# Starting credits of the loop semaphores moved into separate blocks, and the first y and x loads of the output projection moved to the Pool queue

A Trainium2 kernel in raw Bass, reviewed for correctness before it was run.

## The reference

~~~python
import math
import jax
import jax.numpy as jnp
from jax import lax
import numpy as np
D_MODEL = 1024
BATCH = 1
SEQ = 1024
DEPTH = 2
GRID_W = 64
CTX_LEN = 256
N_MIXERS = 2
WIDTH = D_MODEL
NA_HEADS = 16
NA_HEAD_DIM = WIDTH // NA_HEADS
NA_WIN_R = 8
NA_WIN_C = 16
DIFF_HEADS = 8
DIFF_HEAD_DIM = WIDTH // (2 * DIFF_HEADS)
Q_BLOCK = 128
ROPE_BASE = 10000.0
LN_EPS = 1e-5
DEEPNORM_ALPHA = (2.0 * DEPTH) ** 0.25
DEEPNORM_BETA = (8.0 * DEPTH) ** -0.25
N_NA_LAYERS = (DEPTH + 1) // 2
N_DIFF_LAYERS = DEPTH // 2
kernel_name = 'hybrid_natten_diffattn_dit'
def _layer_norm(x, g, b):
    xf = x.astype(jnp.float32)
    mu = jnp.mean(xf, axis=-1, keepdims=True)
    var = jnp.mean(jnp.square(xf - mu), axis=-1, keepdims=True)
    return ((xf - mu) * lax.rsqrt(var + LN_EPS)).astype(x.dtype) * g + b
def _rms_norm(x, g):
    xf = x.astype(jnp.float32)
    ms = jnp.mean(jnp.square(xf), axis=-1, keepdims=True)
    return (xf * lax.rsqrt(ms + LN_EPS)).astype(x.dtype) * g
def _modulation(cond, w_mod, b_mod):
    m = jax.nn.silu(cond) @ w_mod + b_mod
    return jnp.split(m, 3, axis=-1)
def _split_heads(t, n_heads):
    b, n, _ = t.shape
    return t.reshape(b, n, n_heads, -1).transpose(0, 2, 1, 3)
def _merge_heads(t):
    b, h, n, d = t.shape
    return t.transpose(0, 2, 1, 3).reshape(b, n, h * d)
def _softmax_attend(q, k, v, scale):
    s = jnp.einsum('bhqd,bhkd->bhqk', q, k).astype(jnp.float32) * scale
    p = jax.nn.softmax(s, axis=-1).astype(v.dtype)
    return jnp.einsum('bhqk,bhkd->bhqd', p, v)
def _axial_rope_tables(n_tok):
    t = jnp.arange(n_tok, dtype=jnp.int32)
    pos = jnp.stack([t // GRID_W, t % GRID_W], axis=-1).astype(jnp.float32)
    n_freq = DIFF_HEAD_DIM // 4
    inv_freq = ROPE_BASE ** (-jnp.arange(n_freq, dtype=jnp.float32) / n_freq)
    ang = pos[:, :, None] * inv_freq
    return jnp.cos(ang), jnp.sin(ang)
def _apply_axial_rope(x, cos, sin):
    shp = x.shape
    xr = x.reshape(shp[:-1] + (2, 2, shp[-1] // 4))
    x1, x2 = xr[..., 0, :], xr[..., 1, :]
    cos = cos.astype(x.dtype)
    sin = sin.astype(x.dtype)
    out = jnp.stack([x1 * cos - x2 * sin, x2 * cos + x1 * sin], axis=-2)
    return out.reshape(shp)
def _na_mixer(q, k, v, qc, kc, vc, rpb, need_ctx):
    q, k, v = _split_heads(q, NA_HEADS), _split_heads(k, NA_HEADS), _split_heads(v, NA_HEADS)
    kc, vc = _split_heads(kc, NA_HEADS), _split_heads(vc, NA_HEADS)
    b, h, n, d = q.shape
    rows = n // GRID_W
    kr = min(NA_WIN_R, rows)
    n_win = kr * NA_WIN_C
    scale = d ** -0.5
    kg = k.reshape(b, h, rows, GRID_W, d)
    vg = v.reshape(b, h, rows, GRID_W, d)
    q_rows = jnp.moveaxis(q.reshape(b, h, rows, GRID_W, d), 2, 0)
    r_idx = jnp.arange(rows, dtype=jnp.int32)
    row_start = jnp.clip(r_idx - kr // 2, 0, rows - kr)
    w_idx = jnp.arange(GRID_W, dtype=jnp.int32)
    col_start = jnp.clip(w_idx - NA_WIN_C // 2, 0, GRID_W - NA_WIN_C)
    col_idx = col_start[:, None] + jnp.arange(NA_WIN_C, dtype=jnp.int32)
    rpb_cols = rpb[:, :, col_idx - w_idx[:, None] + NA_WIN_C - 1]
    def row_block(args):
        q_r, r, r0 = args
        k_win = lax.dynamic_slice_in_dim(kg, r0, kr, axis=2)[:, :, :, col_idx, :]
        v_win = lax.dynamic_slice_in_dim(vg, r0, kr, axis=2)[:, :, :, col_idx, :]
        bias = rpb_cols[:, r0 + jnp.arange(kr, dtype=jnp.int32) - r + NA_WIN_R - 1]
        s_loc = (jnp.einsum('bhwd,bhiwjd->bhwij', q_r, k_win).astype(jnp.float32) * scale
                 + bias.transpose(0, 2, 1, 3).astype(jnp.float32))
        s_ctx = jnp.einsum('bhwd,bhcd->bhwc', q_r, kc).astype(jnp.float32) * scale
        s = jnp.concatenate([s_loc.reshape(b, h, GRID_W, n_win), s_ctx], axis=-1)
        p = jax.nn.softmax(s, axis=-1).astype(v.dtype)
        p_loc = p[..., :n_win].reshape(b, h, GRID_W, kr, NA_WIN_C)
        return (jnp.einsum('bhwij,bhiwjd->bhwd', p_loc, v_win)
                + jnp.einsum('bhwc,bhcd->bhwd', p[..., n_win:], vc))
    y = lax.map(row_block, (q_rows, r_idx, row_start))
    y = jnp.moveaxis(y, 0, 2).reshape(b, h, n, d)
    y_ctx = None
    if need_ctx:
        y_ctx = _merge_heads(_softmax_attend(_split_heads(qc, NA_HEADS), kc, vc, scale))
    return _merge_heads(y), y_ctx
def _diff_heads(t):
    b, n, _ = t.shape
    return t.reshape(b, n, DIFF_HEADS, 2, DIFF_HEAD_DIM).transpose(0, 2, 3, 1, 4)
def _diff_core(q, k, v, lam, scale):
    s = jnp.einsum('bhmqd,bhmkd->bhmqk', q, k).astype(jnp.float32) * scale
    p = jax.nn.softmax(s, axis=-1)
    a = (p[:, :, 0] - lam * p[:, :, 1]).astype(v.dtype)
    return jnp.einsum('bhqk,bhkv->bhqv', a, v)
def _diff_mixer(q, k, v, qc, kc, vc, lam_params, subln_g, lambda_init, cos, sin, need_ctx):
    scale = DIFF_HEAD_DIM ** -0.5
    lp = lam_params.astype(jnp.float32)
    lam = jnp.exp(jnp.sum(lp[0] * lp[1])) - jnp.exp(jnp.sum(lp[2] * lp[3])) + lambda_init
    q = _apply_axial_rope(_diff_heads(q), cos, sin)
    k = _apply_axial_rope(_diff_heads(k), cos, sin)
    v = _split_heads(v, DIFF_HEADS)
    kc = _diff_heads(kc)
    vc = _split_heads(vc, DIFF_HEADS)
    k_all = jnp.concatenate([k, kc], axis=3)
    v_all = jnp.concatenate([v, vc], axis=2)
    b, h, _, n, d = q.shape
    nb = n // Q_BLOCK
    q_blocks = jnp.moveaxis(q.reshape(b, h, 2, nb, Q_BLOCK, d), 3, 0)
    y = lax.map(lambda qb: _diff_core(qb, k_all, v_all, lam, scale), q_blocks)
    y = jnp.moveaxis(y, 0, 2).reshape(b, h, n, 2 * d)
    def finish(t):
        return _merge_heads(_rms_norm(t, subln_g) * (1.0 - lambda_init))
    y_ctx = None
    if need_ctx:
        y_ctx = finish(_diff_core(_diff_heads(qc), kc, vc, lam, scale))
    return finish(y), y_ctx
def setup_inputs(seed: int = 0) -> dict:
    key = jax.random.key(seed)
    ks = jax.random.split(key, 13)
    f32 = jnp.float32
    x = jax.random.normal(ks[0], (BATCH, SEQ, D_MODEL), f32)
    c = jax.random.normal(ks[1], (BATCH, D_MODEL), f32)
    ctx = jax.random.normal(ks[2], (BATCH, CTX_LEN, D_MODEL), f32)
    c_ctx = jax.random.normal(ks[3], (D_MODEL,), f32)
    w_mod = jax.random.normal(ks[4], (DEPTH, D_MODEL, 3 * D_MODEL), f32) * (0.5 * D_MODEL ** -0.5)
    b_mod = 0.02 * jax.random.normal(ks[5], (DEPTH, 3 * D_MODEL), f32)
    w_in = jax.random.normal(ks[6], (DEPTH, D_MODEL, 4 * WIDTH), f32) * (D_MODEL ** -0.5)
    w_out = jax.random.normal(ks[7], (DEPTH, WIDTH, D_MODEL), f32) * (WIDTH ** -0.5 * DEEPNORM_BETA)
    ln_g = 1.0 + 0.02 * jax.random.normal(ks[8], (DEPTH, D_MODEL), f32)
    ln_b = 0.02 * jax.random.normal(ks[9], (DEPTH, D_MODEL), f32)
    na_rpb = 0.1 * jax.random.normal(ks[10], (N_NA_LAYERS, NA_HEADS, 2 * NA_WIN_R - 1, 2 * NA_WIN_C - 1), f32)
    diff_lambda = 0.1 * jax.random.normal(ks[11], (N_DIFF_LAYERS, 4, DIFF_HEAD_DIM), f32)
    diff_subln_g = 1.0 + 0.02 * jax.random.normal(ks[12], (N_DIFF_LAYERS, 2 * DIFF_HEAD_DIM), f32)
    return {'x': x, 'c': c, 'ctx': ctx, 'c_ctx': c_ctx, 'w_mod': w_mod, 'b_mod': b_mod,
            'w_in': w_in, 'w_out': w_out, 'ln_g': ln_g, 'ln_b': ln_b, 'na_rpb': na_rpb,
            'diff_lambda': diff_lambda, 'diff_subln_g': diff_subln_g}
def reference(x, c, ctx, c_ctx, w_mod, b_mod, w_in, w_out, ln_g, ln_b, na_rpb, diff_lambda, diff_subln_g):
    cos, sin = _axial_rope_tables(x.shape[1])
    for l in range(DEPTH):
        need_ctx = l < DEPTH - 1
        sh, sc, g = _modulation(c, w_mod[l], b_mod[l])
        sh, sc, g = sh[:, None, :], sc[:, None, :], g[:, None, :]
        shc, scc, gc = _modulation(c_ctx, w_mod[l], b_mod[l])
        h = x * (1.0 + sc) + sh
        hc = ctx * (1.0 + scc) + shc
        q, k, v, z = jnp.split(h @ w_in[l], 4, axis=-1)
        if need_ctx:
            qc, kc, vc, zc = jnp.split(hc @ w_in[l], 4, axis=-1)
        else:
            kc, vc = jnp.split(hc @ w_in[l][:, WIDTH:3 * WIDTH], 2, axis=-1)
            qc, zc = None, None
        if l % N_MIXERS == 0:
            y, yc = _na_mixer(q, k, v, qc, kc, vc, na_rpb[l // N_MIXERS], need_ctx)
        else:
            lambda_init = 0.8 - 0.6 * math.exp(-0.3 * l)
            y, yc = _diff_mixer(q, k, v, qc, kc, vc, diff_lambda[l // N_MIXERS], diff_subln_g[l // N_MIXERS],
                                lambda_init, cos, sin, need_ctx)
        out = (y * jax.nn.silu(z)) @ w_out[l]
        x_new = _layer_norm(DEEPNORM_ALPHA * x + (1.0 + g) * out, ln_g[l], ln_b[l])
        if need_ctx:
            out_c = (yc * jax.nn.silu(zc)) @ w_out[l]
            ctx = _layer_norm(DEEPNORM_ALPHA * ctx + (1.0 + gc) * out_c, ln_g[l], ln_b[l])
        x = x_new
    return x
_drawn_inputs = setup_inputs
def setup_inputs(seed=0):
    import zlib
    import numpy as np
    out = dict(_drawn_inputs(seed))
    spreads = {}
    factors = {'b_mod': 4.179, 'na_rpb': 22.377, 'diff_lambda': 4.286, 'diff_subln_g': 31.224}
    for name, (base, spread) in spreads.items():
        noise = np.random.default_rng([zlib.crc32(name.encode()), seed]).standard_normal(out[name].shape)
        drawn = base * np.exp(spread * noise) if base else spread * noise
        out[name] = jnp.asarray(drawn.astype(out[name].dtype))
    for name, factor in factors.items():
        out[name] = (out[name] * factor).astype(out[name].dtype)
    return out
~~~

## The kernel before

This version failed with a semaphore race:

~~~text
SemaphoreRace: DVE (I-1394) waits for semaphore $109 p0_w_hi >= 2, which can be met by Activation (I-789) (incremented it to 1), SP (I-517) (incremented it to 2) and also by Activation (I-789) (incremented it to 1), Activation (I-791) (incremented it to 3): on hardware the wait may pass after either.
~~~

Parts that the change does not touch are left out, as marked.

~~~python
import math
from contextlib import ExitStack
import concourse.bass as bass
import numpy as np
from concourse import mybir
P = 128
D = 1024
SEQ = 1024
CTX = 256
TOK = SEQ + CTX
KT = D // P
NCH = D // P
LAT_TILES, CTX_TILES = SEQ // P, CTX // P
TOK_TILES = LAT_TILES + CTX_TILES
DEPTH = 2
GRID_W = 64
ROWS = SEQ // GRID_W
WIN_R, WIN_C = 8, 16
HEADS = 16
HD = 64
PAD = 63 - (WIN_C - 1)
RPB_W = 2 * WIN_C - 1 + 2 * PAD
RPB_H = 2 * WIN_R - 1
SLOTS = RPB_H - 1
INNER = WIN_R + 1
EPS = 1e-5
ALPHA = (2.0 * DEPTH) ** 0.25
LAMBDA_INIT = 0.8 - 0.6 * math.exp(-0.3 * 1)
SCALE = HD ** -0.5
NEG = -1e30
F32 = mybir.dt.float32
F32R = mybir.dt.float32r
ALU = mybir.AluOpType
ACT = mybir.ActivationFunctionType
AX = mybir.AxisListType.X
GROUPS = [(0, 512), (512, 512), (1024, 256)]
BLOCKS = [2 * D, D, 0, 3 * D]
SWAP16 = [i ^ 16 for i in range(32)]
CREDIT = 1
ROW_PAD = P
AHEAD = 4
def f(ap):
    return ap.bitcast(F32)
class Memory:
    def __init__(self, nc, stack):
        def sb(name, shape, dt=F32):
            return stack.enter_context(nc.sbuf_tensor(name, shape, dt))
# ... lines 48 to 72 left out
        self.psum = stack.enter_context(nc.psum_tensor("acc", [P, 8, 512], F32))
# ... lines 74 to 79 left out
def modulation(nc, m, stack, w_mod, cond_in, b_cols_in, lam_in, sub_in, ident_in, rpb, toeplitz, bands, tile_loads):
    sem = lambda n: stack.enter_context(nc.semaphore("m_" + n))
    slots = [m.w_raw[:, i, :, :].rearrange("p k n -> p (k n)") for i in range(2)] + \
            [b[:, 0:D] for b in (m.k_raw, m.gate, m.y)] + [m.v[:, 0:KT, :].rearrange("p k n -> p (k n)")]
    NS = len(slots)
    PIECES = KT * 2
# ... lines 86 to 93 left out
    sums = m.stats[:, 0:4]
    with nc.Block() as block:
        @block.sync
        def _(sp):
            sp.dma_start(m.cond[:, :, :], cond_in).then_inc(small_in, 16)
# ... lines 99 to 106 left out
        @block.gpsimd
        def _(pool):
            pool.dma_start(lam, rows_broadcast(lam_in, 4 * HD)).then_inc(lam_loaded, 16)
            pool.dma_start(m.sub_gain[:, :], sub_in).then_inc(lam_loaded, 16)
            for h in range(2):
                expand_band(pool, rpb, toeplitz, h, bands)
        @block.scalar
        def _(act):
# ... lines 115 to 152 left out
        def _(pe):
# ... lines 154 to 166 left out
            mm.then_inc(turned, 1)
def expand_band(pool, rpb, toeplitz, h, bands):
    src = rpb[h, :, 63:127]
    pool.dma_start(toeplitz[h].rearrange("w d j -> d w j"),
                   bass.AP(src.tensor, src.offset, [[RPB_W, RPB_H], [-1, GRID_W], [1, GRID_W]])).then_inc(bands, 16)
class LateModulation:
    AHEAD = 3
    def __init__(self, nc, m, stack, w_mod, mod_rows):
        self.nc, self.m, self.w_mod, self.mod_rows = nc, m, w_mod, mod_rows
        sem = lambda n: stack.enter_context(nc.semaphore("x_" + n))
# ... lines 177 to 180 left out
        self.summed, self.reduced, self.row_ready, self.row_stored = sem("summed"), sem("reduced"), sem("row"), sem("stored")
        self.counters = self.loaded + [self.summed, self.reduced, self.row_ready, self.row_stored]
        self.per_slot = [3, 3, 2]
    def load(self, sp, c, u):
# ... lines 185 to 200 left out
                ins = self.nc.vector.tensor_scalar(self.acc[cnd], x, coef, None, ALU.mult)
            else:
                if cnd == 0:
                    v.wait_ge(self.summed, CREDIT + c * 2 * KT + 2 * u)
                ins = self.nc.vector.scalar_tensor_tensor(self.acc[cnd], x, coef, self.acc[cnd], ALU.mult, ALU.add)
            ins.then_inc(self.summed, 1)
    def reduce(self, pe, c):
        pe.wait_ge(self.summed, CREDIT + c * 2 * KT + 2 * KT)
        for cnd in range(2):
            mm = self.nc.tensor.matmul(self.m.psum[0:2, 7, :], self.m.pick[:, cnd, :], self.acc[cnd],
                                       start=(cnd == 0), stop=(cnd == 1))
        mm.then_inc(self.reduced, 1)
    def take_row(self, act, c):
        act.wait_ge(self.row_stored, CREDIT + c * 16)
        act.wait_ge(self.reduced, CREDIT + c * 1 + 1)
        self.nc.scalar.activation(self.row, self.m.psum[0:2, 7, :], ACT.Copy, scale=0.5).then_inc(self.row_ready, 1)
    def store_row(self, sp, c):
        sp.wait_ge(self.row_ready, CREDIT + c * 1 + 1)
        sp.dma_start(self.mod_rows[:, bass.ds(c * 512 + ROW_PAD, 512)], self.row).then_inc(self.row_stored, 16)
def token_buffers(m, l):
    wide = lambda t, n: [t[:, i * D:(i + 1) * D] for i in range(n)]
    pt = m.pt[:, :, :].rearrange("p a n -> p (a n)")
    if l == 0:
        return wide(m.big, 5) + wide(m.aux, 4) + wide(pt, 1)
    v = m.v[:, 0:KT, :].rearrange("p k n -> p (k n)")
    return [m.k_raw[:, 0:D], m.gate[:, 0:D], m.y[:, 0:D], v] + wide(pt, 2) + wide(m.big, 4)
EARLY_TILES = [9, 6]
TOKEN_TILES = [range(0, 4), range(4, 8), range(8, 10)]
def send_for_tokens(sp, m, l, rows, loaded, tiles):
    for t in tiles:
        sp.dma_start(token_buffers(m, l)[t], rows(t)).then_inc(loaded[t // 4], 16)
def load_tokens(nc, m, stack, l, p, rows, loaded):
    sem = lambda n: stack.enter_context(nc.semaphore(f"t{l}_" + n))
    turned, modulated, hi_done, lo_done = sem("turned"), sem("modulated"), sem("hi"), sem("lo")
    TILES = TOKEN_TILES
    buf = token_buffers(m, l)
    tmp = [m.extra_prob[:, i * 512:(i + 1) * 512] for i in range(2)]
    steps = [(g, k) for g in range(3) for k in range(KT)]
    with nc.Block() as block:
        @block.sync
        def _(sp):
            send_for_tokens(sp, m, l, rows, loaded, range(EARLY_TILES[l], TOK_TILES))
            p.load(sp, 0, 0)
            p.load(sp, 0, 1)
        @block.tensor
        def _(pe):
            for n, (g, k) in enumerate(steps):
                if k == 0:
                    pe.wait_ge(loaded[g], 16 * len(TILES[g]))
                if n >= 4:
                    pe.wait_ge(modulated, n - 3)
                for i in range(len(TILES[g])):
                    mm = nc.tensor.transpose(m.psum[:, n % 4, i * P:(i + 1) * P], buf[4 * g + i][:, k * P:(k + 1) * P],
                                             m.ident[:, :])
                mm.then_inc(turned, 1)
        @block.scalar
        def _(act):
            for n, (g, k) in enumerate(steps):
                w = GROUPS[g][1]
                cnd = g // 2
                act.wait_ge(turned, n + 1)
                if n >= 2:
                    act.wait_ge(lo_done, n - 1)
                nc.scalar.activation(tmp[n % 2][:, 0:w], m.bank(n % 4, w), ACT.Identity,
                                     scale=m.mod_cols[:, l, cnd, KT + k:KT + k + 1],
                                     bias=m.mod_cols[:, l, cnd, k:k + 1]).then_inc(modulated, 1)
        @block.vector
        def _(v):
            for n, (g, k) in enumerate(steps):
                t0, w = GROUPS[g]
                v.wait_ge(modulated, n + 1)
                nc.vector.tensor_copy(m.h_hi[:, k, t0:t0 + w], tmp[n % 2][:, 0:w]).then_inc(hi_done, 1)
                v.wait_ge(hi_done, n + 1)
                nc.vector.tensor_tensor(m.h_lo[:, k, t0:t0 + w], tmp[n % 2][:, 0:w], f(m.h_hi[:, k, t0:t0 + w]),
                                        ALU.subtract).then_inc(lo_done, 1)
class Projection:
    def __init__(self, nc, m, stack, l, w_in, rotary):
        self.counters = []
        def sem(n):
            self.counters.append(stack.enter_context(nc.semaphore(f"p{l}_" + n)))
            return self.counters[-1]
        self.nc, self.m, self.w_in, self.l, self.rotary = nc, m, w_in, l, rotary
        self.w_loaded = [sem("w_loaded0"), sem("w_loaded1")]
        self.w_hi, self.w_split, self.proj = sem("w_hi"), sem("w_split"), sem("proj")
        self.evac, self.gate_done = sem("evac"), sem("gate_done")
        self.tanh_done = sem("tanh")
        self.v_turned, self.v_ready = sem("v_turned"), sem("v_ready")
        self.k_own, self.k_ready, self.q_ready = sem("k_own"), sem("k_ready"), sem("q_ready")
        if rotary:
            self.rot_shuffled, self.rot_scaled, self.dve = sem("rot_shuffled"), sem("rot_scaled"), sem("rot_dve")
        self.k_hi, self.q_hi = sem("k_hi"), sem("q_hi")
        lat_only = l == DEPTH - 1
        self.q_groups = 2 if lat_only else 3
        self.q_cols = SEQ if lat_only else TOK
        sizes = [3, 3, self.q_groups, self.q_groups]
        self.cum = [sum(sizes[:b + 1]) for b in range(4)]
        self.G = self.cum[-1]
        self.groups = [(b, g) for b in range(4) for g in range(sizes[b])]
        self.gate_groups = list(range(self.cum[2], self.G))
        self.early_gate = self.gate_groups[:-1]
    def give_credit(self, sp, counters):
        for s in self.counters + counters:
            sp.sem_inc(s, CREDIT)
    def load(self, sp, c, b):
        col = c * P + (BLOCKS[b % 4] + b // 4 * P)
        src = self.w_in[self.l].rearrange("(k p) n -> p k n", p=P)[:, :, bass.ds(col, P)]
        sp.dma_start(self.m.w_raw[:, b % 2, :, :], src).then_inc(self.w_loaded[b % 2], 16)
    def load_second(self, sp):
        for b in (2, 3):
            sp.wait_ge(self.w_split, CREDIT + (b - 1))
            self.load(sp, 0, b)
    def load_next(self, sp, c, blocks=(4, 5, 6, 7)):
        for b in blocks:
            sp.wait_ge(self.w_split, CREDIT + c * 4 + (b - 1))
            self.load(sp, c, b)
    def split_hi_part(self, act, c, b):
        act.wait_ge(self.w_loaded[b % 2], CREDIT + c * 32 + 16 * (b // 2 + 1))
        if b >= 2:
            act.wait_ge(self.proj, CREDIT + c * self.G + ([0] + self.cum)[b - 1])
        self.nc.scalar.activation(self.m.w_hi[:, b % 2, :, :], self.m.w_raw[:, b % 2, :, :], ACT.Copy)\
            .then_inc(self.w_hi, 1)
    def split_lo_part(self, v, c, b):
        v.wait_ge(self.w_hi, CREDIT + c * 4 + (b + 1))
        self.nc.vector.tensor_tensor(self.m.w_lo[:, b % 2, :, :], self.m.w_raw[:, b % 2, :, :],
                                     f(self.m.w_hi[:, b % 2, :, :]), ALU.subtract).then_inc(self.w_split, 1)
    def bank_of(self, j):
        return j % 4 if j < self.cum[2] else 8 - self.G + j
    def product(self, pe, c, j):
        nc, m = self.nc, self.m
        b, g = self.groups[j]
        t0, w = GROUPS[g]
        if g == 0:
            pe.wait_ge(self.w_split, CREDIT + c * 4 + (b + 1))
        if AHEAD <= j < self.cum[2]:
            pe.wait_ge(self.evac, CREDIT + c * self.cum[2] + (j - 3))
        for k in range(KT):
            for i, (wt, ht) in enumerate(((m.w_hi, m.h_hi), (m.w_hi, m.h_lo), (m.w_lo, m.h_hi))):
                mm = nc.tensor.matmul(m.bank(self.bank_of(j), w), wt[:, b % 2, k, :], ht[:, k, t0:t0 + w],
                                      start=(k == 0 and i == 0), stop=(k == KT - 1 and i == 2))
# ... lines 340 to 423 left out
    def rotate(self, v, c, x, block, g):
# ... lines 425 to 433 left out
        v.wait_ge(self.dve, CREDIT + c * 8 + (2 * turn + 2))
    def scale_partner(self, pool, c):
        for turn in range(4):
            a, n = GROUPS[turn % 2]
            rot, sin = self.m.big[:, a:a + n], self.m.aux[:, SEQ + a:SEQ + a + n]
            pool.wait_ge(self.rot_shuffled, CREDIT + c * 4 + (turn + 1))
            self.nc.gpsimd.tensor_tensor(rot, rot, sin, ALU.mult).then_inc(self.rot_scaled, 1)
    def split_k(self, v, c):
# ... lines 442 to 483 left out
class OutWeights:
    def __init__(self, nc, m, stack, l, w_out):
        self.nc, self.m, self.l, self.w_out = nc, m, l, w_out
        sem = lambda n: stack.enter_context(nc.semaphore(f"w{l}_" + n))
# ... lines 488 to 505 left out
def each_chunk(engine, chunk):
    with engine.Fori(0, NCH - 1) as c:
        chunk(c, False)
    chunk(NCH - 1, True)
class Item:
    def __init__(self, head, qt):
        self.head, self.qt = head, qt
        self.local = qt < LAT_TILES
        self.rows = 0
        if self.local:
            r = 2 * qt
            start = [min(max(x - WIN_R // 2, 0), ROWS - WIN_R) for x in (r, r + 1)]
            self.k0 = start[0]
            self.rows = start[1] + WIN_R - start[0]
            self.slot = self.k0 - r + WIN_R - 2
        self.width = CTX + self.rows * GRID_W
        tiles = [LAT_TILES + i for i in range(CTX_TILES)]
        if self.local:
            tiles += [self.k0 // 2 + i for i in range((self.rows + 1) // 2)]
        self.key_tiles = tiles
        self.y_group = head * 3 + qt // 4
def neighbourhood(nc, m, stack, p, out_w, rpb, toeplitz, bands, masks_in, w_mod, mod_rows, y_out):
    l = 0
    counters = []
    def sem(n):
        counters.append(stack.enter_context(nc.semaphore("n_" + n)))
        return counters[-1]
    masks_loaded = stack.enter_context(nc.semaphore("n_masks"))
    bias_loaded, bias_ready, bias_tmp = sem("bias_loaded"), sem("bias_ready"), sem("bias_tmp")
    s_done, raw_max, max_done = sem("s_done"), sem("raw_max"), sem("max_done")
    exp_done, recip_done, p_ready = sem("exp_done"), sem("recip"), sem("p_ready")
    turned, pt_ready, av_done, y_ready, y_stored = sem("turned"), sem("pt_ready"), sem("av_done"), sem("y_ready"), sem("y_stored")
    pad_set = stack.enter_context(nc.semaphore("n_pad"))
    late = LateModulation(nc, m, stack, w_mod, mod_rows)
    counters += late.counters
    items = [Item(h, qt) for h in range(2) for qt in range(TOK_TILES)]
    NI = len(items)
    NL = sum(it.local for it in items)
    WMAX = CTX + (INNER + 1) * GRID_W
    PB = 4
    prob = m.big[:, 0:PB * WMAX].rearrange("p (b n) -> p b n", b=PB)
    mask_w = SLOTS * GRID_W
    inner_w = INNER * GRID_W
    mask = m.aux[:, 0:mask_w + inner_w]
    mask_all, mask_inner = mask[:, 0:mask_w], mask[:, mask_w:]
    bias = m.aux[:, 1536:1536 + 2 * mask_w].rearrange("p (h n) -> p h n", h=2)
    bias_inner = m.aux[:, 1536 + 2 * mask_w:1536 + 2 * (mask_w + inner_w)].rearrange("p (h n) -> p h n", h=2)
    turns = [(i, a, min(4, len(it.key_tiles) - a)) for i, it in enumerate(items) for a in range(0, len(it.key_tiles), 4)]
    of_item = [[n for n, t in enumerate(turns) if t[0] == i] for i in range(NI)]
    NT = len(turns)
    YG = 6
    last_item = [max(i for i, it in enumerate(items) if it.y_group == g) for g in range(YG)]
    local_before = [sum(x.local for x in items[:i]) for i in range(NI + 1)]
    assert NI % 2 == 0 and NT % 6 == 0 and NI % PB == 0
    def stat(i, col):
        return m.stats[:, (i % 4) * 8 + col:(i % 4) * 8 + col + 1]
    with nc.Block() as block:
        @block.sync
        def _(sp):
            p.give_credit(sp, counters)
            sp.dma_start(mask, masks_in).then_inc(masks_loaded, 16)
            def load_bias(c):
                for half in range(2):
                    src = toeplitz[bass.ds(c * 2, 2), :, 1 - half:1 - half + SLOTS, :].rearrange("h w d j -> w h (d j)")
                    sp.dma_start(bias[64 * half:64 * half + 64, :, :], src).then_inc(bias_loaded, 16)
            def chunk(c, last):
                late.load(sp, c, 3)
                late.load(sp, c, 4)
                late.load(sp, c, 5)
                if not last:
                    p.load_next(sp, c, (4,))
                late.load(sp, c, 6)
                late.load(sp, c, 7)
                late.store_row(sp, c)
                if not last:
                    p.load_next(sp, c, (5, 6, 7))
                    for u in range(KT, KT + late.AHEAD):
                        late.load(sp, c, u)
                    sp.wait_ge(max_done, CREDIT + c * NI + NI)
                    load_bias(c + 1)
                else:
                    out_w.load(sp, p)
                sp.wait_ge(y_ready, CREDIT + c * YG + YG)
                sp.dma_start(y_out[bass.ds(c * P, P), :], m.y[:, :]).then_inc(y_stored, 16)
            sp.wait_ge(bands, 32)
            load_bias(0)
            p.load_second(sp)
            for u in range(late.AHEAD):
                late.load(sp, 0, u)
            sp.wait_ge(bands, 16 * HEADS)
            each_chunk(sp, chunk)
            sp.wait_ge(late.row_stored, CREDIT + 16 * NCH)
            sp.wait_ge(y_stored, CREDIT + 16 * NCH)
        @block.gpsimd
        def _(pool):
            nc.gpsimd.memset(prob[:, :, WMAX - GRID_W:WMAX], 0.0).then_inc(pad_set, 1)
            for h in range(2, HEADS):
                expand_band(pool, rpb, toeplitz, h, bands)
            pool.wait_ge(masks_loaded, 16)
            with pool.Fori(0, NCH) as c:
                pool.wait_ge(bias_loaded, CREDIT + c * 32 + 32)
                for h in range(2):
                    nc.gpsimd.tensor_tensor(bias_inner[:, h, :], bias[:, h, 2 * GRID_W:2 * GRID_W + inner_w], mask_inner,
                                            ALU.add).then_inc(bias_tmp, 1)
                for h in range(2):
                    pool.wait_ge(bias_tmp, CREDIT + c * 2 + (h + 1))
                    nc.gpsimd.tensor_tensor(bias[:, h, :], bias[:, h, :], mask_all, ALU.add).then_inc(bias_ready, 1)
        @block.scalar
        def _(act):
# ... lines 615 to 619 left out
            def chunk(c, last):
# ... lines 621 to 625 left out
                def evac(n):
# ... lines 627 to 629 left out
                    nc.scalar.activation(m.pt[:, n % 3, 0:w], m.bank(4 + n % 2, w), ACT.Copy).then_inc(pt_ready, 1)
                p.act_part(act, c, lambda e: e.wait_ge(y_ready, CREDIT + c * YG), lambda e: e.wait_ge(y_stored, CREDIT + c * 16),
                           last, late.take_row)
                exp(0)
# ... lines 634 to 648 left out
        def _(v):
            p.split_lo_part(v, 0, 0)
            p.split_lo_part(v, 0, 1)
            def chunk(c, last):
                def row_max(i):
# ... lines 654 to 660 left out
                    nc.vector.reduce_max(stat(i, 0), m.banks(s, 0, CTX), AX)
                    if it.rows == INNER:
                        b = bias_inner[:, it.head, :]
                    else:
# ... lines 665 to 678 left out
                def gate_y(g):
# ... lines 680 to 683 left out
                    nc.vector.scalar_tensor_tensor(m.y[own, t0:t0 + w], m.psum[own, 6 + g % 2, 0:w], 0.5,
                                                   m.gate[own, t0:t0 + w], ALU.mult, ALU.mult).then_inc(y_ready, 1)
                def late_sums(v, c, part):
                    for u in range(KT)[part * late.AHEAD:][:late.AHEAD if part == 0 else None]:
# ... lines 688 to 708 left out
        def _(pe):
            for j in range(AHEAD):
                p.product(pe, 0, j)
            def chunk(c, last):
                def scores(i):
# ... lines 714 to 718 left out
                    if it.local:
                        k0 = it.k0 * GRID_W
                        parts += [(s, CTX, 256, k0), (s + 1, 0, (it.rows - 4) * GRID_W, k0 + 256)]
                    for b, col, w, key in parts:
                        for part in range(2):
# ... lines 724 to 735 left out
                def values(n):
# ... lines 737 to 741 left out
                    if a == 0 and it.qt % 4 == 0:
                        pe.wait_ge(y_ready, CREDIT + c * YG + max(it.y_group - 1, 0))
                    for t in range(cnt):
                        mm = nc.tensor.matmul(m.psum[:, 6 + it.y_group % 2, (it.qt % 4) * P:(it.qt % 4 + 1) * P],
# ... lines 746 to 748 left out
                def ahead(j):
                    if not last:
                        pe.wait_ge(exp_done, CREDIT + c * NI + (NI - 1 if j < 2 else NI))
                        p.product(pe, c + 1, j)
                p.pe_part(pe, c, lambda e: e.wait_ge(y_ready, CREDIT + c * YG), late.reduce)
                scores(0)
                scores(1)
# ... lines 756 to 758 left out
                for i in range(NI + 1):
                    if i + 2 < NI:
                        scores(i + 2)
                    else:
                        ahead(i + 2 - NI)
                    new = of_item[i] if i < NI else []
                    old = of_item[i - 1] if i else []
                    for n in range(2):
                        if n < len(new):
                            turn(new[n])
                        if n < len(old):
                            values(old[n])
                ahead(3)
            each_chunk(pe, chunk)
def differential(nc, m, stack, p, out_w, rope_in, y_out):
    l = 1
    counters = []
    def sem(n):
        counters.append(stack.enter_context(nc.semaphore("d_" + n)))
        return counters[-1]
    rope_loaded = stack.enter_context(nc.semaphore("d_rope"))
    s_done, max_done, exp_done, coef, p_ready = sem("s_done"), sem("max_done"), sem("exp_done"), sem("coef"), sem("p_ready")
    turned, pt_ready, av_done = sem("turned"), sem("pt_ready"), sem("av_done")
    y_raw, sq_done, ms_done, var_done = sem("y_raw"), sem("sq_done"), sem("ms_done"), sem("var_done")
    root_done, inv_done, diag_ready, spread = sem("root_done"), sem("inv_done"), sem("diag_ready"), sem("spread")
    y_ready, y_stored, fin = sem("y_ready"), sem("y_stored"), sem("fin")
    NQ = LAT_TILES
    KEYS = TOK_TILES
    turns = [(t, a, min(4, KEYS - a)) for t in range(NQ) for a in range(0, KEYS, 4)]
    TPT = 3
    NT = len(turns)
    bufs = [m.big[:, i * TOK:(i + 1) * TOK] for i in range(4)] + [m.extra_prob[:, :]]
    prob = lambda mp, t: bufs[t % 3] if mp == 0 else bufs[3 + t % 2]
    y_sb, sq = m.aux[:, 2048:3072], m.aux[:, 3072:4096]
    stat = lambda t, col: m.stats[:, (t % 2) * 8 + col:(t % 2) * 8 + col + 1]
    eps_col = lambda t: m.stats[:, 32 + t:33 + t]
    variances, roots, inv_rms = (m.stats[:, 40 + i * NQ:40 + (i + 1) * NQ] for i in range(3))
    with nc.Block() as block:
        @block.sync
        def _(sp):
            p.give_credit(sp, counters)
            sp.dma_start(m.aux[:, 0:2 * SEQ].rearrange("p (a n) -> p a n", a=2), rope_in).then_inc(rope_loaded, 16)
            p.load_second(sp)
            def chunk(c, last):
                if not last:
                    p.load_next(sp, c)
                else:
                    out_w.load(sp, p)
                sp.wait_ge(y_ready, CREDIT + c * 2 + 2)
                sp.dma_start(y_out[bass.ds(c * P, P), 0:SEQ], m.y[:, 0:SEQ]).then_inc(y_stored, 16)
            each_chunk(sp, chunk)
            sp.wait_ge(y_stored, CREDIT + 16 * NCH)
        @block.gpsimd
        def _(pool):
            pool.wait_ge(rope_loaded, 16)
            with pool.Fori(0, NCH) as c:
                p.scale_partner(pool, c)
        @block.scalar
        def _(act):
            p.split_hi_part(act, 0, 0)
            p.split_hi_part(act, 0, 1)
            for j in range(3):
                p.evacuate(act, 0, j)
            def chunk(c, last):
                def exp(mp, t):
                    act.wait_ge(max_done, CREDIT + c * 2 * NQ + (2 * t + mp + 1))
                    nc.scalar.activation(prob(mp, t), m.banks(3 * mp, 0, TOK), ACT.Exp,
                                         bias=stat(t, mp), accum_out=stat(t, 2 + mp)).then_inc(exp_done, 1)
                def evac(n):
                    w = turns[n][2] * P
                    act.wait_ge(turned, CREDIT + c * NT + (n + 1))
                    act.wait_ge(av_done, CREDIT + c * NT + max(n - 3, 0))
                    nc.scalar.activation(m.pt[:, n % 4, 0:w], m.bank(6, w), ACT.Copy).then_inc(pt_ready, 1)
                def take_y(half):
                    cols = slice(half * 512, half * 512 + 512)
                    act.wait_ge(av_done, CREDIT + c * NT + 4 * TPT * (half + 1))
                    nc.scalar.activation(y_sb[:, cols], m.bank(7), ACT.Copy).then_inc(y_raw, 1)
                    act.wait_ge(y_raw, CREDIT + c * 2 + (half + 1))
                    nc.scalar.activation(sq[:, cols], y_sb[:, cols], ACT.Square).then_inc(sq_done, 1)
                p.act_part(act, c, lambda e: e.wait_ge(y_ready, CREDIT + c * 2), lambda e: e.wait_ge(y_stored, CREDIT + c * 16),
                           last)
                exp(0, 0)
# ... lines 841 to 868 left out
        def _(v):
# ... lines 870 to 872 left out
            def chunk(c, last):
# ... lines 874 to 895 left out
                def finish(half):
# ... lines 897 to 900 left out
                    v.wait_ge(fin, CREDIT + c * 2 + (half + 1))
                    nc.vector.tensor_tensor(m.y[:, cols], y_sb[:, cols], m.gate[:, cols], ALU.mult).then_inc(y_ready, 1)
                p.dve_part(v, c, last)
                row_max(0, 0)
# ... lines 905 to 926 left out
        def _(pe):
            for j in range(AHEAD):
                p.product(pe, 0, j)
            def chunk(c, last):
# ... lines 931 to 957 left out
                def ahead(j):
                    if not last:
                        pe.wait_ge(exp_done, CREDIT + c * 2 * NQ + (2 * NQ - 1 if j < 3 else 2 * NQ))
                        p.product(pe, c + 1, j)
                p.pe_part(pe, c, lambda e: e.wait_ge(y_ready, CREDIT + c * 2))
                scores(0, 0)
                scores(1, 0)
# ... lines 965 to 982 left out
                values(NT - 1)
                ahead(2)
                pe.wait_ge(sq_done, CREDIT + c * 2 + 2)
                for t in range(NQ):
                    nc.tensor.matmul(m.psum[:, 6, t:t + 1], sq[:, t * P:(t + 1) * P], m.mean_mat[:, 0:1],
                                     start=True, stop=True).then_inc(ms_done, 1)
                ahead(3)
                for half in range(2):
                    pe.wait_ge(diag_ready, CREDIT + c * NQ + 4 * (half + 1))
                    nc.tensor.matmul(m.bank(6 + half), m.mean_mat[:, :], sq[:, half * 512:half * 512 + 512],
                                     start=True, stop=True).then_inc(spread, 1)
            each_chunk(pe, chunk)
def project(nc, m, stack, l, out_w, y_in, gate_of, mod_rows, b_gate, ln_g, ln_b, rows, out_rows, tiles,
            after_store=lambda sp, stored: None):
    sem = lambda n: stack.enter_context(nc.semaphore(f"o{l}_" + n))
    y_loaded, x_loaded = ([sem(f"{n}{s}") for s in range(2)] for n in ("y", "x"))
    stored = [sem(f"stored{s}") for s in range(2)]
    y_hi, y_ready, mm_done = sem("y_hi"), sem("y_ready"), sem("mm_done")
    rows_in, gains, dve, psum_free, x_free = sem("rows_in"), sem("gains"), sem("dve"), sem("psum_free"), sem("x_free")
    var_done, root_done, normed = sem("var"), sem("root"), sem("normed")
    if l == 0:
        cols_in, cols_turned, cols_done = sem("cols_in"), sem("cols_turned"), sem("cols_done")
    x_buf = [m.big[:, s * D:(s + 1) * D] for s in range(2)]
    t_buf = [m.big[:, (2 + s) * D:(3 + s) * D] for s in range(2)]
    b_row = m.big[:, 4 * D:5 * D]
    gain = [m.aux[:, s * D:(s + 1) * D] for s in range(2)]
    g_row, beta_row = m.aux[:, 2 * D:3 * D], m.aux[:, 3 * D:4 * D]
    conds = 2 if tiles > LAT_TILES else 1
    def stat(i, a, b):
        return m.stats[:, (i % 2) * 24 + a:(i % 2) * 24 + b]
    def send_for_y(queue, i):
        queue.dma_start(m.w_raw[:, i % 2, :, :], y_in.rearrange("(k p) n -> p k n", p=P)[:, :, i * P:(i + 1) * P])\
            .then_inc(y_loaded[i % 2], 16)
    with nc.Block() as block:
        @block.sync
        def _(sp):
            send_for_y(sp, 0)
            sp.dma_start(x_buf[0], rows(0)).then_inc(x_loaded[0], 16)
            send_for_y(sp, 1)
            for cnd in range(conds):
                sp.dma_start(gain[cnd], rows_broadcast(gate_of(cnd), D)).then_inc(rows_in, 16)
            sp.dma_start(b_row, rows_broadcast(b_gate[l, :], D)).then_inc(rows_in, 16)
            sp.dma_start(g_row, rows_broadcast(ln_g[l, :], D)).then_inc(rows_in, 16)
            sp.dma_start(beta_row, rows_broadcast(ln_b[l, :], D)).then_inc(rows_in, 16)
            if l == 0:
                for cnd in range(2):
                    sp.dma_start(m.v[2 * KT * cnd:2 * KT * (cnd + 1), KT, :],
                                 mod_rows[cnd, ROW_PAD + D:ROW_PAD + 3 * D].rearrange("(k p) -> k p", p=P)).then_inc(cols_in, 16)
            after_store(sp, stored)
        @block.gpsimd
        def _(pool):
            pool.dma_start(x_buf[1], rows(1)).then_inc(x_loaded[1], 16)
            for i in range(2, tiles):
                pool.wait_ge(y_ready, i - 1)
                send_for_y(pool, i)
                pool.wait_ge(x_free, i - 1)
                pool.dma_start(x_buf[i % 2], rows(i)).then_inc(x_loaded[i % 2], 16)
        @block.scalar
        def _(act):
            def split_y(i):
                act.wait_ge(y_loaded[i % 2], 16 * (i // 2 + 1))
                if i >= 2:
                    act.wait_ge(mm_done, i - 1)
                nc.scalar.activation(m.w_hi[:, i % 2, :, :], m.w_raw[:, i % 2, :, :], ACT.Copy).then_inc(y_hi, 1)
            split_y(0)
            split_y(1)
            for i in range(tiles):
                act.wait_ge(var_done, i + 1)
                nc.scalar.activation(stat(i, 15, 16), stat(i, 14, 15), ACT.Sqrt).then_inc(root_done, 1)
                act.wait_ge(normed, i + 1)
                act.dma_start(out_rows(i), t_buf[i % 2]).then_inc(stored[i % 2], 16)
                if i + 2 < tiles:
                    split_y(i + 2)
            for s in range(2):
                act.wait_ge(stored[s], 16 * (tiles // 2))
        @block.vector
        def _(v):
            count = [0]
            def after(ins):
                count[0] += 1
                ins.then_inc(dve, 1)
                v.wait_ge(dve, count[0])
            def split_y(i):
                v.wait_ge(y_hi, i + 1)
                nc.vector.tensor_tensor(m.w_lo[:, i % 2, :, :], m.w_raw[:, i % 2, :, :], f(m.w_hi[:, i % 2, :, :]),
                                        ALU.subtract).then_inc(y_ready, 1)
            split_y(0)
            split_y(1)
            v.wait_ge(rows_in, 16 * (3 + conds))
            for cnd in range(conds):
                nc.vector.scalar_tensor_tensor(gain[cnd], gain[cnd], 1.0, b_row, ALU.add, ALU.add).then_inc(gains, 1)
            if l == 0:
# ... lines 1075 to 1080 left out
            v.wait_ge(gains, conds)
            for i in range(tiles):
                t, x = t_buf[i % 2], x_buf[i % 2]
                b = 2 * (i % 3)
                v.wait_ge(mm_done, i + 1)
# ... lines 1086 to 1088 left out
                v.wait_ge(psum_free, i + 1)
                v.wait_ge(x_loaded[i % 2], 16 * (i // 2 + 1))
                nc.vector.scalar_tensor_tensor(t, x, ALPHA, t, ALU.mult, ALU.add).then_inc(x_free, 1)
                v.wait_ge(x_free, i + 1)
                nc.vector.bn_stats(stat(i, 0, 6), t[:, 0:512])
                after(nc.vector.bn_stats(stat(i, 6, 12), t[:, 512:D]))
# ... lines 1095 to 1100 left out
                nc.vector.tensor_tensor(t, t, beta_row, ALU.add).then_inc(normed, 1)
                if i + 2 < tiles:
                    split_y(i + 2)
        @block.tensor
        def _(pe):
            if l == 0:
                pe.wait_ge(cols_in, 32)
                nc.tensor.transpose(m.psum[:, 6, 0:4 * KT], m.v[0:4 * KT, KT, :], m.ident[0:4 * KT, 0:4 * KT])\
                    .then_inc(cols_turned, 1)
            for i in range(tiles):
                pe.wait_ge(y_ready, i + 1)
                if i >= 3:
                    pe.wait_ge(psum_free, i - 2)
# ... lines 1114 to 1122 left out
def backbone(nc, x, ctx, cond, w_mod, b_cols, b_gate, w_in, w_out, ln_g, ln_b, rpb, lam, sub_g, ident, rope, masks, out):
    scratch = lambda n, s: nc.dram_tensor(n, s, F32, kind="Internal").ap()
# ... lines 1125 to 1130 left out
    with ExitStack() as stack:
        m = Memory(nc, stack)
        bands = stack.enter_context(nc.semaphore("bands"))
        loaded = [[stack.enter_context(nc.semaphore(f"t{l}_loaded{g}")) for g in range(3)] for l in range(DEPTH)]
# ... lines 1135 to 1171 left out
def kernel(x, c, ctx, c_ctx, w_mod, b_mod, w_in, w_out, ln_g, ln_b, na_rpb, diff_lambda, diff_subln_g):
    import concourse.bacc as bacc
    from concourse.bass_utils import run_bass_kernel_spmd
    a = np.ascontiguousarray
# ... lines 1176 to 1187 left out
    args = [nc.dram_tensor("in_" + n, v.shape, mybir.dt.from_np(v.dtype), kind="ExternalInput").ap() for n, v in arrays.items()]
    out = nc.dram_tensor("out", (SEQ, D), F32, kind="ExternalOutput").ap()
# ... lines 1190 to 1193 left out
~~~

## The change

The per-chunk loops wait on counters that start from a credit of 1. The credits are now given by a module-level `give_credit`, which opens its own SP-only block, so the block boundary orders every credit before any engine's increment or wait. Projection counters get theirs before the token load issues the first weight loads; the attention counters get theirs just before their main block. In `project`, all y and x tile loads now come from Pool, so each load semaphore is fed by one queue.

~~~diff
--- before.py
+++ after.py
@@ -233,8 +233,9 @@
     sem = lambda n: stack.enter_context(nc.semaphore(f"t{l}_" + n))
     turned, modulated, hi_done, lo_done = sem("turned"), sem("modulated"), sem("hi"), sem("lo")
     TILES = TOKEN_TILES
     buf = token_buffers(m, l)
+    give_credit(nc, p.counters)
     tmp = [m.extra_prob[:, i * 512:(i + 1) * 512] for i in range(2)]
     steps = [(g, k) for g in range(3) for k in range(KT)]
     with nc.Block() as block:
         @block.sync
@@ -272,8 +273,14 @@
                 nc.vector.tensor_copy(m.h_hi[:, k, t0:t0 + w], tmp[n % 2][:, 0:w]).then_inc(hi_done, 1)
                 v.wait_ge(hi_done, n + 1)
                 nc.vector.tensor_tensor(m.h_lo[:, k, t0:t0 + w], tmp[n % 2][:, 0:w], f(m.h_hi[:, k, t0:t0 + w]),
                                         ALU.subtract).then_inc(lo_done, 1)
+def give_credit(nc, counters):
+    with nc.Block() as block:
+        @block.sync
+        def _(sp):
+            for s in counters:
+                sp.sem_inc(s, CREDIT)
 class Projection:
     def __init__(self, nc, m, stack, l, w_in, rotary):
         self.counters = []
         def sem(n):
@@ -297,11 +304,8 @@
         self.G = self.cum[-1]
         self.groups = [(b, g) for b in range(4) for g in range(sizes[b])]
         self.gate_groups = list(range(self.cum[2], self.G))
         self.early_gate = self.gate_groups[:-1]
-    def give_credit(self, sp, counters):
-        for s in self.counters + counters:
-            sp.sem_inc(s, CREDIT)
     def load(self, sp, c, b):
         col = c * P + (BLOCKS[b % 4] + b // 4 * P)
         src = self.w_in[self.l].rearrange("(k p) n -> p k n", p=P)[:, :, bass.ds(col, P)]
         sp.dma_start(self.m.w_raw[:, b % 2, :, :], src).then_inc(self.w_loaded[b % 2], 16)
@@ -555,15 +559,15 @@
     NT = len(turns)
     YG = 6
     last_item = [max(i for i, it in enumerate(items) if it.y_group == g) for g in range(YG)]
     local_before = [sum(x.local for x in items[:i]) for i in range(NI + 1)]
+    give_credit(nc, counters)
     assert NI % 2 == 0 and NT % 6 == 0 and NI % PB == 0
     def stat(i, col):
         return m.stats[:, (i % 4) * 8 + col:(i % 4) * 8 + col + 1]
     with nc.Block() as block:
         @block.sync
         def _(sp):
-            p.give_credit(sp, counters)
             sp.dma_start(mask, masks_in).then_inc(masks_loaded, 16)
             def load_bias(c):
                 for half in range(2):
                     src = toeplitz[bass.ds(c * 2, 2), :, 1 - half:1 - half + SLOTS, :].rearrange("h w d j -> w h (d j)")
@@ -791,13 +795,13 @@
     prob = lambda mp, t: bufs[t % 3] if mp == 0 else bufs[3 + t % 2]
     y_sb, sq = m.aux[:, 2048:3072], m.aux[:, 3072:4096]
     stat = lambda t, col: m.stats[:, (t % 2) * 8 + col:(t % 2) * 8 + col + 1]
     eps_col = lambda t: m.stats[:, 32 + t:33 + t]
+    give_credit(nc, counters)
     variances, roots, inv_rms = (m.stats[:, 40 + i * NQ:40 + (i + 1) * NQ] for i in range(3))
     with nc.Block() as block:
         @block.sync
         def _(sp):
-            p.give_credit(sp, counters)
             sp.dma_start(m.aux[:, 0:2 * SEQ].rearrange("p (a n) -> p a n", a=2), rope_in).then_inc(rope_loaded, 16)
             p.load_second(sp)
             def chunk(c, last):
                 if not last:
@@ -1015,11 +1019,8 @@
             .then_inc(y_loaded[i % 2], 16)
     with nc.Block() as block:
         @block.sync
         def _(sp):
-            send_for_y(sp, 0)
-            sp.dma_start(x_buf[0], rows(0)).then_inc(x_loaded[0], 16)
-            send_for_y(sp, 1)
             for cnd in range(conds):
                 sp.dma_start(gain[cnd], rows_broadcast(gate_of(cnd), D)).then_inc(rows_in, 16)
             sp.dma_start(b_row, rows_broadcast(b_gate[l, :], D)).then_inc(rows_in, 16)
             sp.dma_start(g_row, rows_broadcast(ln_g[l, :], D)).then_inc(rows_in, 16)
@@ -1030,13 +1031,14 @@
                                  mod_rows[cnd, ROW_PAD + D:ROW_PAD + 3 * D].rearrange("(k p) -> k p", p=P)).then_inc(cols_in, 16)
             after_store(sp, stored)
         @block.gpsimd
         def _(pool):
-            pool.dma_start(x_buf[1], rows(1)).then_inc(x_loaded[1], 16)
-            for i in range(2, tiles):
-                pool.wait_ge(y_ready, i - 1)
+            for i in range(tiles):
+                if i >= 2:
+                    pool.wait_ge(y_ready, i - 1)
                 send_for_y(pool, i)
-                pool.wait_ge(x_free, i - 1)
+                if i >= 2:
+                    pool.wait_ge(x_free, i - 1)
                 pool.dma_start(x_buf[i % 2], rows(i)).then_inc(x_loaded[i % 2], 16)
         @block.scalar
         def _(act):
             def split_y(i):
~~~

## The check

The check is the build for the chip, then a run in the instruction-level simulator with its race detector on. The run must end, and the outputs must be finite and agree with the reference within bounds. The ways it can end:

A. it passes
B. a data race: two accesses to the same memory (SBUF, PSUM or DRAM) that nothing orders, a PSUM bank conflict among them
C. a semaphore race: a wait that different increments can meet, or an increment or clear that is not ordered with a wait and can change what the wait sees
D. deadlock or hang: instructions wait on each other for ever, whether the build finds the cycle, the simulator stops, or the run times out
E. NaN or inf turns up in an output or on the way
F. wrong values: finite, but they differ from the reference by more than the check allows
G. a read of memory that was never written or still holds another tile's data, or an access out of bounds
H. the build refuses the kernel: no space, an operand or instruction that the hardware rules do not allow, or a check of the builder such as low-precision accumulation
I. the chip stops the program with an error

## The review, before the run

**The reported race.** Before, SP raised `p0_w_hi` while Activation was already raising it. DVE's wait for 2 could therefore be met by credit plus one copy or by two copies. Now `give_credit(nc, p.counters)` closes its block before `load_tokens` opens its own. The count is then 1 from the credit, 2 after block 0 and 3 after block 1. `CREDIT + c * 4 + (b + 1)` gives 2 and 3, and only Activation raises the semaphore after the credit. The same argument covers every counter with one computing producer.

This relies on a block's end holding all engines, including those with no body in it. The kernel already relies on that: `load_tokens` has no Pool body, yet Pool's `memset` in `neighbourhood` writes `m.big`, which held layer 0 token tiles.

**Coverage.** `Projection.counters` holds 15 semaphores, or 18 with rotary. Each is credited once per layer, since the method and both its visible calls are gone. In `neighbourhood` the call follows `counters += late.counters`. In `differential` it follows the last `sem(...)`. `masks_loaded`, `pad_set`, `rope_loaded` and `bands` carry no credit, and their waits add none.

**DMA counters with a credit.**
- `w_loaded[0]` goes 1, 17, 33. Activation waits for 17 and 33, so all 16 increments are needed each time. Block 2 is sent only after `w_split` shows block 0 consumed.
- `bias_loaded` waits for both halves: 1 + 32c + 32. The next pair waits for `max_done` of the whole chunk.
- `row_stored` has one store in flight, because `take_row` waits for `CREDIT + c * 16` first.
- The visible `y_stored` waits include the credit, and SP's final wait covers all eight stores. The reuse guard for `m.y` itself is not shown.

**project on Pool.** Tiles 0 and 1 go out without waits, in the order y0, x0, y1, x1. For i = 2, `y_ready >= 1` means DVE has read `w_raw` slot 0. DVE waited for `y_hi`, so Activation has read it too. `x_free >= 1` means `x_buf[0]` was consumed. Each `y_loaded` and `x_loaded` semaphore has one DMA in flight. For layer 0, 10 tiles give 5 per slot, matching `16 * (i // 2 + 1)`. Tiles 0 and 1 need nothing from DVE, so no cycle appears. SP still sends gains, rows and columns, and `rows_in` and `cols_in` are waited for at their full sums.

**Memory across the new blocks.** `give_credit` touches no SBUF, PSUM or DRAM. Token tiles or weights in flight over the boundary are still covered by `loaded` and `w_loaded`. `y_in` is complete because SP waits for `y_stored` before the attention block ends. Shapes, layouts, arithmetic and PSUM banks are unchanged.

**Least trusted place: `bands`.** Pool sends heads 0 and 1 in `modulation` and heads 2 to 15 in `neighbourhood`, all on one semaphore. SP does `sp.wait_ge(bands, 32)` before `load_bias(0)`. No visible wait makes head 2's DMA start after heads 0 and 1 have landed. The Trainium skill's page "DMA: Bandwidth & Descriptors" says DMAs of one queue do not complete in order and that two in flight must not share a count. Read strictly, heads 0 and 2 could supply the 32 while head 1's band is still landing.

In practice heads 0 and 1 have the rest of modulation and the token load to finish. The verdict depends on whether the detector orders one queue's DMAs, or whether a block's end drains them. The old failure came very early in `neighbourhood`, possibly before SP reached this wait, so it does not clear it. Every other visible wait on a DMA semaphore takes a full sum or has one transfer in flight.

The rest of the attention code is not touched, but this run may be the first to get past the old stop.

Chances: A 44, B 9, C 30, D 4, E 1, F 5, G 2, H 3, I 2.

Forecast: A

## The result

The version passed the check.

## Why

**The credits.** In the version before, SP raised every counter by `CREDIT` inside the attention block, while the other engines were already running. `self.counters` starts with `w_loaded0`, `w_loaded1`, `w_hi`, and the old method raised them in that order. The wait in `split_hi_part` for block 0 is on `w_loaded[0]`, so it could pass once that credit arrived, and Activation's copy could raise `w_hi` before SP's credit did.

The tool message shows this overlap: `Activation (I-789) (incremented it to 1), SP (I-517) (incremented it to 2)`. Two Activation increments could also meet the DVE wait for 2.

Now `give_credit(nc, p.counters)` opens and closes its own block before `load_tokens` opens its main one, and the others get the same treatment. The credit is therefore counted before any other increment. After it, `w_hi` stands at 1 and only Activation raises it. `CREDIT + c * 4 + (b + 1)` asks for 2 and then 3, and each value has one history.

This rests on a block's end holding every engine. The kernel needs that elsewhere too: Pool's `memset` into `m.big` in `neighbourhood` follows token tiles that TensorE read in `load_tokens`.

**Slips that would break it.**
- Crediting `p.counters` a second time in `neighbourhood` would start `w_hi` at 2. DVE's wait for 2 would then be met before the first copy.
- Calling `give_credit(nc, counters)` before `counters += late.counters` would leave `row_stored` at 0. `act.wait_ge(self.row_stored, CREDIT + c * 16)` at c = 0 would never pass.
- Leaving out the projection's credit would leave `w_loaded[0]` at 16 against a wait for 17, with block 2 sent only after `w_split` moves.

None of these three was run.

**The loads in `project`.** Pool sends y0, x0, y1, x1 without waiting. For i = 2, `pool.wait_ge(y_ready, i - 1)` asks for 1. DVE gives that after reading `w_raw` slot 0, and DVE itself waited for Activation's copy through `y_hi`. `pool.wait_ge(x_free, i - 1)` likewise holds back the next write of `x_buf[0]`.

At i = 4 Pool waits for `y_ready` 3, which DVE gives in `split_y(2)` at the end of its trip i = 0. The visible lines of that trip need tile 0 and, in `split_y(2)`, y2, all of which Pool sends before i = 4, so no cycle forms there. Without the `y_ready` guard, y2 could overwrite slot 0 while it is being read (not run).

**DMA counts.** `w_loaded` and `bias_loaded` are waited for at full sums, and no further transfer of the same counter starts until the data has been consumed.

**What the evidence does not settle.** The change has two parts, and no run shows one without the other. The old code in `project` fed both `y_loaded` semaphores and `x_loaded[0]` from SP first and Pool later, and no message shows that this was refused.

The pass also shows that `sp.wait_ge(bands, 32)` was accepted while heads 2 to 15 raise the same counter. It does not show whether a block's end, the order within Pool's queue or a left-out line accounts for that.

## On a chip

The Trainium skill's page "DMA: Bandwidth & Descriptors" says that transfers of one queue need not complete in order and that two in flight on one semaphore can satisfy a wait early. No visible wait makes heads 0 and 1 land before head 2 starts raising `bands`, so unless a block's end does, `sp.wait_ge(bands, 32)` remains open on a chip, although those two have the rest of modulation and the token load to finish. No chip run is shown.

## The review in hindsight

The forecast was right. The deciding step was counting `w_hi` from the credit on ("1 from the credit, 2 after block 0 and 3 after block 1") and checking that every counter is credited once, after its list is complete. The closed block gives each of those counts one history.

The review named `bands` as the least trusted place and gave C 30. The simulator accepted that wait. The review had said that the verdict hung on how the detector orders one queue or a block's end, and no printed line answers this, so the doubt was fair.

One thing is thin. "SP raised `p0_w_hi` while Activation was already raising it" is stated without the mechanism. The order of `self.counters` gives it: the `w_loaded0` credit can release Activation's copy before the `w_hi` credit is given. The review also does not ask whether the old `project` loads, with SP first and Pool later on one semaphore, needed changing at all.

## What to carry to other kernels

When a semaphore gets a starting value from one engine and counts from another, check that the starting value is ordered before the first ordinary increment. The run before this one was refused because the two could arrive in either order; the version with the starting values in their own closed block passed. When such code moves, check that each counter is credited exactly once and after its list is complete. For DMA counters, check that each wait asks for the full sum of every transfer that can be in flight on that counter by then, except those that start only after the counted ones have landed; the skill's DMA page asks for one semaphore per slot in flight.
